# A change to a kernel

A Trainium2 kernel in Tile. Each change is traced through the code before it is run; then its result is given, and at the end why.

## The inputs

From the reference program:

~~~python
D_MODEL = 1024
BATCH = 1
SEQ = 1024
DEPTH = 1
MEM_LEN = 256
MIX_W = 512
N_BRANCH = 3
S5_GROUP_CH = 16
S5_GROUPS = MIX_W // S5_GROUP_CH
S5_STATE = 64
GLA_HEADS = 4
GLA_DK = 64
GLA_DV = 128
GLA_GATE_RANK = 16
GLA_TAU = 16.0
GLA_CHUNK = 64
ATT_GROUPS = ((128, 1), (512, 4), (2048, 16))
ATT_HEADS_PER_GROUP = 4
N_ATT_HEADS = ATT_HEADS_PER_GROUP * len(ATT_GROUPS)
ATT_HEAD_DIM = MIX_W // ATT_HEADS_PER_GROUP
ATT_BLOCK = 128
ALIBI_MAX_EXP = 8.0
X_HEADS = 4
X_HEAD_DIM = D_MODEL // X_HEADS
D_FF = 4 * D_MODEL
RMS_EPS = 1e-6
PROJ_WIDTHS = (MIX_W,
               GLA_HEADS * GLA_DK,
               GLA_HEADS * GLA_DK,
               GLA_HEADS * GLA_DV,
               GLA_GATE_RANK,
               GLA_HEADS * GLA_DV,
               N_ATT_HEADS * ATT_HEAD_DIM,
               N_ATT_HEADS * ATT_HEAD_DIM,
               N_ATT_HEADS * ATT_HEAD_DIM,
               N_BRANCH * D_MODEL)
D_IN = sum(PROJ_WIDTHS)
~~~

The reference program's inputs, by name, type and shape:

~~~text
x: float32 [1, 1024, 1024]
mem: float32 [1, 256, 1024]
g_mix: float32 [1, 1024]
w_in: float32 [1, 1024, 9744]
s5_a_re: float32 [1, 32, 64]
s5_a_im: float32 [1, 32, 64]
s5_log_step: float32 [1, 32]
s5_b_re: float32 [1, 32, 64, 16]
s5_b_im: float32 [1, 32, 64, 16]
s5_c_re: float32 [1, 32, 16, 64]
s5_c_im: float32 [1, 32, 16, 64]
s5_d: float32 [1, 512]
w_glu: float32 [1, 512, 512]
b_glu: float32 [1, 512]
w_gla_gate: float32 [1, 16, 256]
b_gla_gate: float32 [1, 256]
g_gla_out: float32 [1, 128]
w_branch: float32 [1, 3, 512, 1024]
w_out: float32 [1, 1024, 1024]
g_mem: float32 [1024]
g_cross: float32 [1, 1024]
w_xq: float32 [1, 1024, 1024]
w_xkv: float32 [1, 1024, 2048]
w_xo: float32 [1, 1024, 1024]
g_mlp: float32 [1, 1024]
w_up: float32 [1, 1024, 4096]
w_down: float32 [1, 4096, 1024]
g_final: float32 [1024]
~~~

## The kernel

This version passes the check below. Parts that the changes do not touch are left out, as marked.

~~~python
import math
from contextlib import ExitStack
import numpy as np
import concourse.bass as bass
import concourse.tile as tile
from concourse import mybir
F32 = mybir.dt.float32
F32R = mybir.dt.float32r
U8 = mybir.dt.uint8
AF = mybir.ActivationFunctionType
ALU = mybir.AluOpType
AX = mybir.AxisListType
PSUM = bass.MemoryType.PSUM
DRAM = bass.MemoryType.DRAM
P = 128
D = 1024
SEQ = 1024
NT = SEQ // P
KD = D // P
FF = 4096
MEM = 256
EPS = 1e-6
C_U, C_GQ, C_GK, C_GV, C_LR, C_AQ, C_AK, C_AV, C_GT = 0, 512, 768, 1024, 1536, 2064, 3600, 5136, 6672
LEVELS = (64, 32, 16, 8, 4, 2, 1)
DIL = (1, 4, 8)
L5 = 8
NCH = SEQ // L5
MW = 5
QS_POOL = 0
PR_ACT = 0
NI = 6
N_WARM = 14
GV_AT = 1
DEF2 = 4
OUT = (NT, P, KD, P)
NWAIT = 2
NSUB = 2
S5_SAVED = {"GTr": [4, 128], "GTi": [4, 128], "CLr": [576], "CLi": [576], "Tz": [8, 128], "ctab": [516], "stab": [516]}
MAGIC = 12582912.0
PI2 = (6.28125, 0.0019350051879882812, 2 * math.pi - 6.28125 - 0.0019350051879882812)
PI_IN = float(np.nextafter(np.float32(math.pi), np.float32(0)))
RATE = {"s5prep": 0.5, "s5a": 0.9, "gprep": 0.7, "gla": 1.0, "s5b": 1.0, "att": 0.8, "merge": 0.7, "tail": 1.8, "loadx": 0.1, "cross": 2.0, "cross2": 2.0, "norm1": 0.8, "norm2": 1.8, "yb": 0.8}
GLA_PRE = (0, 2, 4, 6, 8)
GLA_L0 = 4
GLA_SP = 2
GLA_LV = (0, 2, 4, 6)
GLA_OUT = (0, 2, 4, 5, 7, 9)
GLA_O1 = 4
GLA_PER = 16
GATES_EARLY = [(1, j) for j in range(4)] + [(0, j) for j in range(4)] + [(2, 0)]
MARKS = []
class Sides:
    def __init__(self):
        self.live = []
    def add(self, gen, rate):
        s = [gen, rate, 0.0]
        self.live.append(s)
        return s
    def tick(self, w=1.0):
        for s in list(self.live):
            s[2] += s[1] * w
            while s[2] >= 1.0 and s in self.live:
                s[2] -= 1.0
                self._step(s)
    def _step(self, s):
        try:
            next(s[0])
        except StopIteration:
            self.live.remove(s)
    def finish(self, s):
        while s in self.live:
            self._step(s)
def body(tc, I, out, dbg=None, stop=None):
    nc = tc.nc
    PE, V, S, G, SP = nc.tensor, nc.vector, nc.scalar, nc.gpsimd, nc.sync
    es = ExitStack()
    uid = [0]
    def T(pool, shape, tag, dt=F32, bufs=None):
        uid[0] += 1
        return pool.tile(shape, dt, tag=tag, name=f"{tag}_{uid[0]}", bufs=bufs)
    def tap(name, ap):
        if dbg is not None and name in dbg:
            SP.dma_start(dbg[name], ap)
    def pool(name, **kw):
        return tc.tile_pool(name=name, bufs=1, **kw)
    def open_pool(name, **kw):
        cm = pool(name, **kw)
        p = cm.__enter__()
        return p, lambda: cm.__exit__(None, None, None)
# ... lines 90 to 93 left out
    pm = es.enter_context(tc.tile_pool(name="pm", bufs=3, space=PSUM))
    pq = es.enter_context(tc.tile_pool(name="pq", bufs=5, space=PSUM))
    dr = es.enter_context(tc.tile_pool(name="dr", bufs=1, space=DRAM))
    es.enter_context(tc.manual_schedule())
    def mtile(shape):
        return T(pm, shape, "m")
    def qtile(shape):
        return T(pq, shape, "q")
    def tt(eng, o, a, b, op):
        return eng.tensor_tensor(out=o, in0=a, in1=b, op=op)
    def mul(o, a, b, eng=None):
        return tt(eng or V, o, a, b, ALU.mult)
    def add(o, a, b, eng=None):
        return tt(eng or V, o, a, b, ALU.add)
    def sub(o, a, b, eng=None):
        return tt(eng or V, o, a, b, ALU.subtract)
    def ts(o, a, s1, op0, s2=None, op1=None, eng=None):
        kw = {} if op1 is None else dict(op1=op1)
        return (eng or V).tensor_scalar(out=o, in0=a, scalar1=s1, scalar2=s2, op0=op0, **kw)
    def stt(o, a, s, b, op0, op1):
        return V.scalar_tensor_tensor(out=o, in0=a, scalar=s, in1=b, op0=op0, op1=op1)
    def act(o, a, f, **kw):
        return S.activation(o, a, f, **kw)
    def f(ap):
        return ap.bitcast(F32)
    def split(hi, lo, src):
        S.copy(hi, src)
        sub(lo, src, f(hi))
    last = [""]
    def mark(nm):
        if dbg is not None:
            MARKS.append((nm, last[0]))
    def mm(o, l, r, start=True, stop=True):
        i = PE.matmul(o, l, r, start=start, stop=stop)
        last[0] = i.ins.name if hasattr(i, 'ins') else getattr(i, 'name', '')
    npool, close_n = open_pool("n0", side="right")
    xs = []
    def p0_x(t, q):
        x = T(npool, [P, KD, P], "x", bufs=4)
        q.dma_start(x, I["x"][t])
        xs.append(x)
    p0_x(0, SP)
    gv = T(cst, [P, 5, KD], "gv")
    G.dma_start(gv, I["c_g"])
    ident = T(cst, [P, P], "ident")
    S.dma_start(ident, I["c_ident"])
    lmask = T(cst, [P, 7 * 64], "lmask", U8)
    mhalf = T(cst, [P, 8], "mhalf")
    V.memset(mhalf, -0.5)
# ... lines 143 to 149 left out
    def tr(o, a):
        n = a.shape[0]
        PE.transpose(o, a, ident[:n, :n])
    A_hi = T(slot, [P, KD * SEQ], "A_hi", F32R)
    A_lo = T(slot, [P, KD * SEQ], "A_lo", F32R)
    H = [a.rearrange("p (k n) -> p k n", k=KD) for a in (A_hi, A_lo)]
    H2 = [a.rearrange("p (h k n) -> p h k n", h=2, k=KD) for a in (A_hi, A_lo)]
    sides = Sides()
    state = {}
    blocks = []
    def plan(src):
        blocks.append(src if isinstance(src, list) else [src])
    def kp(ap):
        return ap.rearrange("(k p) c -> p k c", p=P)
    w_in = I["w_in"]
    def win(c0, n=256):
        plan(kp(w_in[:, c0:c0 + n]))
    for j in range(2):
        win(C_LR + 264 * j, 264)
    for c in (C_U, C_U + 256, C_GQ, C_GK):
        win(c)
    for i, (n, j) in enumerate(GATES_EARLY):
        if i == GV_AT:
            win(C_GV)
# ... lines 174 to 193 left out
    NB = FF // 256
# ... lines 195 to 199 left out
    HB = 1056
    class Stream:
        def __init__(self):
            self.i = 0
            self.n_load = 0
            self.raw = []
            self.hl = {}
            self.todo = []
            for x in range(3):
                if x == 2:
                    p0_x(1, SP)
                self.load()
            p0_x(2, SP)
            self.begin(0)
        def load(self):
            i, half = divmod(self.n_load, 2)
            self.n_load += 1
            if i >= len(blocks):
                return
            src = blocks[i]
            k, c = src[0].shape[1], sum(x.shape[2] for x in src)
            r = T(wp, [P, HB], "raw", bufs=3)
            v = r[:, :k // 2 * c].rearrange("p (k c) -> p k c", k=k // 2)
            a = 0
            for x in src:
                SP.dma_start(v[:, :, a:a + x.shape[2]], x[:, half * (k // 2):(half + 1) * (k // 2), :])
                a += x.shape[2]
            self.raw.append(r)
        def begin(self, i):
            if i >= len(blocks):
                return
            src = blocks[i]
            k, c = src[0].shape[1], sum(x.shape[2] for x in src)
            hi = T(wp, [P, 2 * HB], "whi", F32R, bufs=2)
            lo = T(wp, [P, 2 * HB], "wlo", F32R, bufs=2)
            self.hl[i] = (hi, lo, k, c)
            n = k * c
            for q in range(4):
                self.todo.append((hi[:, q * n // 4:(q + 1) * n // 4], lo[:, q * n // 4:(q + 1) * n // 4], q, n // 4))
        def tick(self):
            if self.todo:
                hi, lo, q, n = self.todo.pop(0)
                a = (q % 2) * n
                split(hi, lo, self.raw[0][:, a:a + n])
                if q % 2:
                    self.raw.pop(0)
                    self.load()
        def next(self, ahead=True):
            i = self.i
            self.i += 1
            while self.todo:
                self.tick()
            if ahead:
                self.begin(i + 1)
            hi, lo, k, c = self.hl.pop(i)
            return [x[:, :k * c].rearrange("p (k c) -> p k c", k=k) for x in (hi, lo)]
    ws = Stream()
    clock = [0.0, 0]
    TICK = 1280.0
    late = []
    def defer(fn, n=1):
        late.append((clock[1] + n, fn))
    def flush():
        while late:
            late.pop(0)[1]()
    def spend(ns):
        clock[0] += ns
        while clock[0] >= TICK:
            clock[0] -= TICK
            clock[1] += 1
            while late and late[0][0] <= clock[1]:
                late.pop(0)[1]()
            if clock[1] % 2 == 0:
                ws.tick()
            sides.tick()
    def gemm(ps, lhs, rhs, K):
        for k in range(K):
            lh, ll = lhs(k)
            rh, rl = rhs(k)
            n = 1
            for d in rh.shape[1:]:
                n *= d
            ns = max(107.0, n / 2.4)
            mm(ps, lh, rh, start=(k == 0), stop=False)
            mm(ps, lh, rl, start=False, stop=False)
            mm(ps, ll, rh, start=False, stop=(k == K - 1))
            if k < K - 1:
                spend(3 * ns)
        clock[0] += 3 * ns
    def both(fn):
        return lambda k: (fn(0, k), fn(1, k))
    def rstd(r, ss, n, width):
        ts(r, ss, 1.0 / n, ALU.mult, EPS, ALU.add, eng=G)
        tt(G, r, r, mhalf[:, :width], ALU.pow)
    def root_a(ss):
        n = ss[0].shape[1] // P
        ps = qtile([P, 4])
        for t in range(n):
            for i, a in enumerate(ss):
                mm(ps[:, t:t + 1], a[:, t * P:(t + 1) * P], ones[:, 0:1], start=(i == 0), stop=(i == len(ss) - 1))
        r = T(ev, [P, 4], "rs4", bufs=3)[:, :n]
        ts(r, ps[:, :n], EPS, ALU.add)
        tt(G, r, r, mhalf[:, :n], ALU.pow)
        return r
    def root_b(r, dg):
        n = r.shape[1]
        dg = dg.rearrange("p (t n) -> p t n", n=P)
        mul(dg, ident.unsqueeze(1).to_broadcast([P, n, P]), r.unsqueeze(2).to_broadcast([P, n, P]))
        ps = qtile([P, n * P])
        mm(ps, ones, dg.rearrange("p t n -> p (t n)"))
        return ps
    def tile_sq(p, x):
        sq = T(p, [P, KD, P], "sq", bufs=1 if p is not npool else 2)
        act(sq, x, AF.Square, scale=1.0 / 32)
        red = T(p, [P, P], "red", bufs=2)
        V.tensor_reduce(out=red, in_=sq.rearrange("p k n -> p n k"), op=ALU.add, axis=AX.X)
        return red
    def tile_scale(x, rs, g):
        for k in range(KD):
            stt(x[:, k, :], x[:, k, :], g[:, k:k + 1], rs, ALU.mult, ALU.mult)
    def tile_split(dst, x, t):
        for q in range(2):
            k = slice(4 * q, 4 * q + 4)
            split(dst[0][:, k, t * P:(t + 1) * P], dst[1][:, k, t * P:(t + 1) * P], x[:, k, :])
    gin, close_gin = open_pool("gin")
    gob = T(gin, [P, P], "gob")
    lm32 = T(npool, [P, 7 * 64], "lm32")
    wg = T(gin, [16, 256], "wg")
    bg = T(gin, [P, 2], "bg")
    hs = {}
    def p0_a(t):
        hs[t] = tile_sq(npool, xs[t])
    def p0_m(t):
        hs[t] = root_a([hs[t]])
    def p0_r(t):
        hs[t] = root_b(hs[t], T(npool, [P, P], "rs", bufs=2))
    def p0_s(t):
        tile_scale(xs[t], hs.pop(t), gv[:, 0])
    def p0_b(t):
        tile_split(H, xs[t], t)
    RG_d = T(dr, [P, NT, 512], "RG_d")
    U_d = T(dr, [P, 32, L5, 16], "U_d")
    GT_d = T(dr, [3, KD, P, SEQ], "GT_d")
    YB_d = [T(dr, [P, 4, SEQ], f"YB_d{x}", F32R) for x in range(2)]
    M1_d = T(dr, [KD, P, SEQ], "M1_d")
    s5_d = {n: [T(dr, [P] + w, f"{n}_d{q}") for q in range(4)] for n, w in S5_SAVED.items()}
    LR = T(gin, [P, NT, 16], "LR")
    def r_evac(j, t, ps):
        c0, n = (16, 248) if j == 0 else (0, 264)
        d0 = 0 if j == 0 else 248
        if j == 0:
            S.copy(LR[:, t, :], ps[:, 0:16])
        sg = T(ev, [P, 512], "e1", bufs=2)[:, :n]
        act(sg, ps[:, c0:c0 + n], AF.Sigmoid)
        rg = T(ev, [P, 512], "e2", bufs=2)[:, :n]
        mul(rg, ps[:, c0:c0 + n], sg)
        a = 0
        while a < n:
            b = min(n, a + P - (d0 + a) % P)
            o = (d0 + a) % P
            mul(rg[:, a:b], rg[:, a:b], gob[:, o:o + b - a], eng=G)
            a = b
        SP.dma_start(RG_d[:, t, d0:d0 + n], rg)
    rho = T(cst, [P, 16], "rho")
    def s5a(p, prm):
        N = 16
        def t_(n=N):
            return T(p, [P, n], f"s5t{uid[0]}")
        are, aim, lst, dD, i32, Br, Bi, Cr, Ci = prm
        yield
        D0 = T(p, [32, N, 16], "D0")
        mul(D0, dD.unsqueeze(2).to_broadcast([32, N, 16]), i32.unsqueeze(1).to_broadcast([32, N, 16]))
        step, er, th = t_(), t_(), t_()
        act(step, lst, AF.Exp)
# ... lines 374 to 382 left out
        n_, a_, b_ = t_(), t_(), t_()
        ts(n_, th, 1.0 / (2 * math.pi), ALU.mult, MAGIC, ALU.add)
        ts(n_, n_, MAGIC, ALU.subtract)
        stt(a_, n_, -PI2[0], th, ALU.mult, ALU.add)
        stt(a_, n_, -PI2[1], a_, ALU.mult, ALU.add)
        stt(a_, n_, -PI2[2], a_, ALU.mult, ALU.add)
        ts(a_, a_, PI_IN, ALU.min, -PI_IN, ALU.max)
        sn, cs = t_(), t_()
        act(sn, a_, AF.Sin)
        act(b_, a_, AF.Abs)
        yield
        ts(b_, b_, -1.0, ALU.mult, math.pi / 2, ALU.add)
        act(cs, b_, AF.Sin)
        yield
# ... lines 397 to 409 left out
        mul(x2, m1, aim)
        sub(ci, x1, x2)
        mul(ci, ci, dn)
        yield
        tmp1, tmp2 = T(p, [P, N, 4], "pw1"), T(p, [P, N, 4], "pw2")
        def cmul(dst, a, b, n):
            d, s1, s2 = slice(*dst), slice(*a), b
            w = [P, N, n]
            br = PWr[:, :, s2:s2 + 1].to_broadcast(w)
            bi = PWi[:, :, s2:s2 + 1].to_broadcast(w)
            t1, t2 = tmp1[:, :, :n], tmp2[:, :, :n]
            mul(t1, PWr[:, :, s1], br)
            mul(t2, PWi[:, :, s1], bi)
            sub(PWr[:, :, d], t1, t2)
            mul(t1, PWr[:, :, s1], bi)
            mul(t2, PWi[:, :, s1], br)
            add(PWi[:, :, d], t1, t2)
# ... lines 427 to 446 left out
        r2c, r2s, rc, rs = t_(), t_(), t_(), t_()
# ... lines 448 to 460 left out
        for qd in range(4):
# ... lines 462 to 465 left out
            def lamB(o, a, b, eng):
                mul(o, a[:, js, 7::-1].unsqueeze(3).to_broadcast(w4),
                    b[:, js, :].unsqueeze(2).to_broadcast(w4), eng=eng)
# ... lines 469 to 489 left out
            def lamC(o, a, b, eng):
                mul(o, a[:, js, :].unsqueeze(3).to_broadcast(w9),
                    b[:, js, :].unsqueeze(2).to_broadcast(w9), eng=eng)
            ct = T(p, [P, 4, 9, 16], "ct", bufs=2)
            lamC(CLr, PWr, Cr, V)
            lamC(ct, PWi, Ci, G)
            yield
            sub(CLr, CLr, ct)
            ct = T(p, [P, 4, 9, 16], "ct", bufs=2)
            lamC(CLi, PWr, Ci, V)
            lamC(ct, PWi, Cr, G)
            yield
            fl = lambda a: a.rearrange("p a b c -> p (a b c)")
            stt(fl(CLi), fl(CLi), -1.0, fl(ct), ALU.mult, ALU.subtract)
            G.dma_start(s5_d["CLr"][qd], fl(CLr))
            G.dma_start(s5_d["CLi"][qd], fl(CLi))
# ... lines 506 to 513 left out
            for s in range(L5):
                for x in range(2):
                    SP.dma_start(s5_d["Tz"][qd][s * 16:(s + 1) * 16, x::2, :],
                                 Kpad[x * 16:(x + 1) * 16, :, (7 - s) * 16:(7 - s) * 16 + 128])
            yield
# ... lines 519 to 522 left out
            V.tensor_copy(ctab[:, :, 1], rc[:, js])
            V.tensor_copy(stab[:, :, 1], rs[:, js])
            n = 1
            while n < NCH:
                d, a = slice(n + 1, 2 * n + 1), slice(1, n + 1)
                wb = [P, 4, n]
                bc, bs = (x[:, :, n:n + 1].to_broadcast(wb) for x in (ctab, stab))
                mul(ctab[:, :, d], ctab[:, :, a], bc)
                mul(x1[:, :, :n], stab[:, :, a], bs)
                sub(ctab[:, :, d], ctab[:, :, d], x1[:, :, :n])
                mul(stab[:, :, d], ctab[:, :, a], bs)
                mul(x1[:, :, :n], stab[:, :, a], bc)
# ... lines 535 to 544 left out
    def late_loads():
        G.dma_start(gob, I["g_gla_out"].partition_broadcast(P))
        yield
        G.dma_start(lm32, I["c_lmask"])
        G.dma_start(wg, I["w_gla_gate"])
        G.dma_start(bg, I["b_gla_gate"])
        yield
        G.dma_start(s5prm[0], I["s5_a_re"])
        G.dma_start(s5prm[1], I["s5_a_im"])
        yield
        for x in range(2):
            G.dma_start(s5prm[2][x * 64:(x + 1) * 64, :], I["s5_log_step"][x].partition_broadcast(64))
        yield
        G.dma_start(s5prm[3], I["s5_d"])
        G.dma_start(s5prm[4], I["c_id16"])
        yield
        for i, nm in enumerate(("s5_b_re", "s5_b_im", "s5_c_re", "s5_c_im")):
            G.dma_start(s5prm[5 + i], I[nm])
            yield
    lload = late_loads()
    wps = mtile([P, 512])
    for i in range(N_WARM):
        mm(wps[:, :P], ones, ones)
    p0_a(0)
    p0_m(0)
    p0_r(0)
    p0_s(0)
    ws.tick()
    ws.tick()
    p0_x(3, SP)
    p0_b(0)
    ws.tick()
    ws.tick()
    w01 = [ws.next()]
    p0_a(1)
    p0_m(1)
    p0_r(1)
    p0_s(1)
    ws.tick()
    ws.tick()
    p0_a(2)
    p0_m(2)
    def p1_gemm(t, j):
        w = w01[j]
        ps = mtile([P, 264])
        gemm(ps, both(lambda x, k: H[x][:, k, t * P:(t + 1) * P]), both(lambda x, k: w[x][:, k, :]), KD)
        r_evac(j, t, ps)
    next(lload)
    for t in range(NT):
        p1_gemm(t, 0)
        if t == 0:
            w01.append(ws.next(ahead=False))
        if t + 3 < NT:
            p0_a(t + 3)
        if t + 3 < NT:
            p0_m(t + 3)
        if t + 2 < NT:
            p0_r(t + 2)
        if t + 1 < NT:
            p0_b(t + 1)
        if t + 2 < NT:
            p0_s(t + 2)
        if t + 4 < NT:
            p0_x(t + 4, SP)
        if t < NI:
            p1_gemm(t, 1)
        next(lload, None)
    ws.begin(2)
    for _ in lload:
        pass
    V.tensor_copy(lmask, lm32)
    close_n()
    s5ap, close_s5a = open_pool("s5a", side="right")
    sd_s5a = sides.add(s5a(s5ap, s5prm), RATE["s5prep"])
    for t in range(NI, NT):
        for _ in range(4 // (NT - NI)):
            ws.tick()
        p1_gemm(t, 1)
    tap("hT_hi", f(A_hi))
    def fm(w, evac, rhs, nf=2, nh=2, K=KD, width=512, mid=None):
        for h in range(nh):
            for fi in range(nf):
                if h == 1 and fi == 0 and mid is not None:
                    mid()
                ps = mtile([P, width])
                gemm(ps, both(lambda x, k: w[x][:, k, fi * P:(fi + 1) * P]), both(lambda x, k: rhs(x, k, h)), K)
                evac(fi, h, ps)
    def fmH(w, evac):
        fm(w, evac, lambda x, k, h: H[x][:, k, h * 512:(h + 1) * 512])
    def tm(w, evac, lhs, n=256, K=KD, nt=NT, pre=None):
        for t in range(nt):
            if pre is not None:
                pre(t)
            ps = mtile([P, n])
            gemm(ps, both(lambda x, k: lhs(x, k, t)), both(lambda x, k: w[x][:, k, :]), K)
            evac(t, ps)
    alt = [0]
    def cp(o, a):
        alt[0] ^= 1
        if alt[0]:
            S.copy(o, a)
        else:
            V.tensor_copy(o, a)
    def s5b(p, GH):
        got = [{} for _ in range(5)]
        def load(qd, names):
            if qd > 3:
                return
            for n in names:
                two = n in ("Ut", "ctab", "stab")
                t = got[qd][n] = T(p, [P, 8, P] if n == "Ut" else [P] + S5_SAVED[n], n, bufs=2 if two else 1)
                G.dma_start(t, U_d[:, 8 * qd:8 * qd + 8].rearrange("p g s c -> p g (s c)") if n == "Ut" else s5_d[n][qd])
# ... lines 657 to 661 left out
        for qd in range(4):
# ... lines 663 to 673 left out
            SS = []
            for l in ("GTr", "GTi"):
                o = qtile([P, 4, P])
                for j in range(4):
                    for x in range(2):
                        mm(o[x * 64:(x + 1) * 64, j, :], cur[l][:, j, x * 64:(x + 1) * 64], Ug[:, 2 * j + x, :])
                SS.append(o)
                yield
            Sr, Si = SS
# ... lines 683 to 691 left out
            mul(Vi, Si, c1)
            sub(Vi, Vi, vb)
            yield
            load(qd + 1, ("GTr", "GTi"))
            for v in (Vr, Vi):
                for j in range(4):
                    V.tensor_tensor_scan(out=v[:, j, :], data0=rho[:, j0 + j:j0 + j + 1].to_broadcast([P, NCH]),
                                         data1=v[:, j, :], initial=0.0, op0=ALU.mult, op1=ALU.add)
                yield
            load(qd + 1, ("ctab", "stab"))
# ... lines 702 to 716 left out
            CL = [cur[n].rearrange("p (a b) -> p a b", a=4) for n in ("CLr", "CLi")]
# ... lines 718 to 738 left out
    def gla_prep(p, B):
        LRT = [T(ev, [16, 512], "e1", bufs=2) for q in range(2)]
# ... lines 741 to 780 left out
    def gla(p, B, GQ, GK, GV):
# ... lines 782 to 785 left out
        def tpair(tp, base):
            sl = slice(tp * 256, (tp + 1) * 256)
            b, q_, k_ = B[:, :, sl], GQ[:, :, sl], GK[:, :, sl]
            s = {}
            def at(tick, fn):
                ev_list.append((base + tick, len(ev_list), fn))
            def e0():
                s["Qe"] = T(p, [P, 2, 256], "Qe", bufs=2)
                s["Ke"] = T(p, [P, 2, 256], "Ke")
                s["dp"] = T(ev, [P, 512], "e1", bufs=2).rearrange("p (h n) -> p h n", h=2)
                act(s["Qe"], b, AF.Exp, scale=1.0 / 16)
                bb = b.rearrange("p h (t n) -> p h t n", n=P)
                sub(s["Ke"].rearrange("p h (t n) -> p h t n", n=P), bb[:, :, :, P - 1:P].to_broadcast([P, 2, 2, P]), bb)
                mul(s["dp"], q_, k_, eng=G)
            def e1():
                mul(s["Qe"], s["Qe"], q_)
                act(s["Ke"], s["Ke"], AF.Exp, scale=1.0 / 16)
            def e2():
                Ke = s["Ke"]
                mul(Ke[:, 1, :], Ke[:, 1, :], k_[:, 1, :], eng=G)
                mul(Ke[:, 0, :], Ke[:, 0, :], k_[:, 0, :])
            def e3():
                s["dg"] = dg = qtile([P, 4, 2])
                pst = s["pst"] = qtile([P, 4, P])
                for t in range(2):
                    for hp in range(2):
                        mm(dg[:, t * 2 + hp, :], s["dp"][:, hp, t * P:(t + 1) * P], hsum)
                for t in range(2):
                    for hp in range(2):
                        tr(pst[:, t * 2 + hp, :], s["Ke"][:, hp, t * P:(t + 1) * P])
            def e4():
                s["KeT"] = T(p, [P, 4, P], "KeT", bufs=2)
                S.copy(s["KeT"], s["pst"])
                s["ST"] = T(p, [P, 8, P], "ST", bufs=2)
                mul(s["ST"], s["dg"].rearrange("p a x -> p (a x)").unsqueeze(2).to_broadcast([P, 8, P]),
                    ident.unsqueeze(1).to_broadcast([P, 8, P]))
            for i, fn in enumerate((e0, e1, e2, e3, e4)):
                at(GLA_PRE[i], fn)
            def level(li, Hh, l0):
# ... lines 825 to 827 left out
                def ea():
                    E = r["E"] = T(p, [P, 2, 256], "E", bufs=2)
                    ev_ = r["ev"] = E.rearrange("p h (b x n) -> p h b x n", x=2, n=Hh)
                    ref = bv[:, :, :, 0, Hh - 1:Hh].to_broadcast([P, 2, nb, Hh])
                    sub(ev_[:, :, :, 1, :], bv[:, :, :, 1, :], ref, eng=G)
                    sub(ev_[:, :, :, 0, :], ref, bv[:, :, :, 0, :])
                    act(E, E, AF.Exp, scale=1.0 / 16)
                def eb():
                    E = r["E"]
                    Kt = r["Kt"] = T(p, [P, 2, 256], "Kt", bufs=2)
                    Qt = r["Qt"] = gla_st["Qt"][li % 2]
                    mul(Kt[:, 1, :], E[:, 1, :], k_[:, 1, :], eng=G)
                    mul(Kt[:, 0, :], E[:, 0, :], k_[:, 0, :])
                    for x in range(2):
                        o = slice(x * 64, (x + 1) * 64)
                        qv = q_.rearrange("p h (b x n) -> p h b x n", x=2, n=Hh)[o, :, :, 1, :]
                        mul(Qt[o, :, x, :].rearrange("p h (b n) -> p h b n", n=Hh), r["ev"][o, :, :, 1, :], qv)
                def ec():
                    ps = r["pl"] = qtile([P, 8, 64])
                    for t in range(2):
                        for hp in range(2):
                            a = t * 2 + hp
                            mm(ps[:, 2 * a:2 * a + 2, :], r["Kt"][:, hp, t * P:(t + 1) * P],
                               r["Qt"][:, hp, :, t * 64:(t + 1) * 64])
                def ed():
                    n1 = 64 // Hh
                    V.copy_predicated(
                        s["ST"].rearrange("p h (b x n) -> p h b x n", x=2, n=Hh)[:, :, :, 1, :],
                        lmask[:, li * 64:(li + 1) * 64].rearrange("p (b n) -> p b n", n=Hh).unsqueeze(1).to_broadcast([P, 8, n1, Hh]),
                        r["pl"].rearrange("p h (b n) -> p h b n", n=Hh))
# ... lines 858 to 865 left out
                def oa():
                    po = r["po"] = qtile([P, 4, P])
                    for hp in range(2):
                        mm(po[:, 2 * hp:2 * hp + 2, :], s["Qe"][:, hp, t * P:(t + 1) * P], St[:, hp, :, :], stop=False)
                        for h in (2 * hp, 2 * hp + 1):
                            mm(po[:, h, :], s["ST"][:, t * 4 + h, :], GV[:, tg, h * P:(h + 1) * P], start=False, stop=(h % 2 == 1))
                    pu = r["pu"] = qtile([P, 2, P])
                    for hp in range(2):
                        for x in range(2):
                            h = 2 * hp + x
                            mm(pu[x * 64:(x + 1) * 64, hp, :], s["KeT"][:, t * 2 + hp, x * 64:(x + 1) * 64], GV[:, tg, h * P:(h + 1) * P])
                def ob():
                    rg = r["rg"] = T(p, [P, 512], "rg")
                    SP.dma_start(rg, RG_d[:, tg, :])
                    for hp in range(2):
                        for x in range(2):
                            o = slice(x * 64, (x + 1) * 64)
                            stt(St2[o, hp, x, :], St[o, hp, x, :], eEnd[o, hp, tg:tg + 1], r["pu"][o, hp, :], ALU.mult, ALU.add)
                    st = r["st"] = T(ev, [P, 8], "gst", bufs=2)
                    jk = T(ev, [P, 512], "e1", bufs=2)
                    for h in range(4):
                        act(jk[:, h * P:(h + 1) * P], r["po"][:, h, :], AF.Square, accum_out=st[:, h:h + 1])
                    rstd(st[:, 4:8], st[:, 0:4], P, 4)
                def oc():
                    o1 = r["o1"] = T(ev, [P, 4, P], "e2", bufs=2)
                    mul(o1, r["po"], r["st"][:, 4:8].unsqueeze(2).to_broadcast([P, 4, P]))
                def od():
                    o2 = r["o1"].rearrange("p h d -> p (h d)")
                    mul(o2, o2, r["rg"], eng=G)
                def oe():
                    pt = r["pt"] = qtile([P, 4, P])
                    for h in range(4):
                        tr(pt[:, h, :], r["o1"][:, h, :])
                def of():
                    hi = T(p, [P, 4, P], "sp_hi", F32R)
                    lo = T(p, [P, 4, P], "sp_lo", F32R)
                    split(hi, lo, r["pt"])
                    for x, y in enumerate((hi, lo)):
                        G.dma_start(YB_d[x][:, :, tg * P:(tg + 1) * P], y)
# ... lines 905 to 913 left out
        for tick, _, fn in ev_list:
# ... lines 915 to 918 left out
    def u_evac(j):
        ub = T(gin, [P, 16, L5, 16], "GK" if j else "GQ")
        def fn(s, ps):
            cp(ub[:, :, s, :], ps.rearrange("p (g c) -> p g c", c=16))
            if s == L5 - 1:
                SP.dma_start(U_d[:, 16 * j:16 * (j + 1)], ub)
        return fn
# ... lines 926 to 929 left out
    GQ = T(gin, [P, 2, SEQ], "GQ")
    GK = T(gin, [P, 2, SEQ], "GK")
    GV = T(gin, [P, NT, 512], "GV")
    GB = T(gin, [P, 2, SEQ], "B")
    fmH(ws.next(), lambda fi, h, ps: act(GQ[:, fi, h * 512:(h + 1) * 512], ps, AF.Copy, scale=0.125))
    fmH(ws.next(), lambda fi, h, ps: S.copy(GK[:, fi, h * 512:(h + 1) * 512], ps))
    def gate_evac(n, j):
        def fn(fi, h, ps):
            o = T(ev, [P, 512], "e3", bufs=3)
            cp(o, ps)
            SP.dma_start(GT_d[n, 2 * j + fi, :, h * 512:(h + 1) * 512], o)
        return fn
# ... lines 942 to 951 left out
    def p2():
# ... lines 953 to 958 left out
        GH = state["GH"] = [T(ghp, [P, 4, SEQ], f"GH{x}", F32R) for x in range(2)]
# ... lines 960 to 975 left out
    YA = [T(ypool, [P, 4, SEQ], f"YA{x}", F32R) for x in range(2)]
    def glu_evac(fi, h, ps):
        sl = slice(h * 512, (h + 1) * 512)
        sg = T(ev, [P, 512], "e1", bufs=2)
        act(sg, ps, AF.Sigmoid, bias=bgl[:, fi:fi + 1])
        y = T(ev, [P, 512], "e2", bufs=2)
        add(y, f(GH[0][:, fi, sl]), f(GH[1][:, fi, sl]))
        mul(y, y, sg)
        defer(lambda: split(YA[0][:, fi, sl], YA[1][:, fi, sl], y))
    fm(ws.next(), glu_evac, lambda x, k, h: GH[x][:, k, h * 512:(h + 1) * 512], nf=4, K=4)
    tap("YA_hi", f(YA[0]))
    def yb_load():
        for k in range(4):
            for x in range(2):
                G.dma_start(GH[x][:, k, :], YB_d[x][:, k, :])
                yield
# ... lines 992 to 994 left out
    LOOK = 3
    def branch(n, j, Y, src, dst, sig=None):
        flush()
        seq = [(fi, h) for h in range(2) for fi in range(4)]
# ... lines 999 to 1027 left out
    def dst0(fi, h, ps, lg, m):
        m0 = state["m0", fi, h] = T(ypool, [P, 512], "m0", bufs=8)
        mul(m0, ps, lg)
    def dst1(j):
        def dst(fi, h, ps, lg, m):
            o = T(ev, [P, 512], "e2", bufs=2)
            mul(o, ps, lg)
            add(o, o, state["m0", fi, h], eng=G)
            SP.dma_start(M1_d[4 * j + fi, :, h * 512:(h + 1) * 512], o)
        return dst
# ... lines 1038 to 1050 left out
    def perm(ap, d):
        return ap if d == 1 else ap.rearrange("p (r m) -> p m r", r=d)
    def nat(ap, d):
        return ap if d == 1 else ap.rearrange("p (m r) -> p m r", r=d)
# ... lines 1055 to 1080 left out
        def stB(h, b):
            pr, kb, n = res[h, b]
            ps = qtile([P, 2, P])
            for i in range(n):
                tr(ps[:, i, :], pr[:, i * P:(i + 1) * P])
            pt = T(apool, [P, 2, P], "pt", bufs=2)
            S.copy(pt[:, :n, :], ps[:, :n, :])
            res[h, b] = (pt, kb, n)
        def stC(h, b):
            pt, kb, n = res.pop((h, b))
            if b % 4 == 0:
                oacc[0] = qtile([P, 512])
            po = oacc[0][:, (b % 4) * P:(b % 4 + 1) * P]
            for i in range(n):
                mm(po, v[:, kb + i, h * P:(h + 1) * P], pt[:, i, :], start=(i == 0), stop=(i == n - 1))
            if b % 4 == 3:
                cp(O[:, h, (b - 3) * P:(b + 1) * P], oacc[0])
# ... lines 1098 to 1112 left out
    def merge(ip, O):
# ... lines 1114 to 1116 left out
        for g in range(3):
            d = DIL[g]
            L = T(opool, [16, 2, P], f"L{g}")
# ... lines 1120 to 1131 left out
        N = [16, P]
# ... lines 1133 to 1136 left out
        def nv(g, w):
            d = DIL[g]
            return Lt[g][:, w, :] if d == 1 else Lt[g][:, w, :].rearrange("a (r m) -> a m r", r=d)
        def nn(t, g):
            d = DIL[g]
            return t if d == 1 else t.rearrange("a (m r) -> a m r", r=d)
# ... lines 1143 to 1160 left out
        def wload(u):
            h, c = units[u]
            wbs[u] = []
            for g in range(3):
                w = T(opool, [P, 256], f"wb{g}", bufs=2)
                SP.dma_start(w, W_d[ip][g][h * 8 + 2 * c:h * 8 + 2 * c + 2, :].rearrange("a n -> (a n)").partition_broadcast(P))
                wbs[u].append(w)
# ... lines 1168 to 1176 left out
            def ov(g):
                d = DIL[g]
                return O[g][:, h, :].rearrange("p (r m) -> p m r", r=d)[:, c * (256 // d):(c + 1) * (256 // d), :]
# ... lines 1180 to 1187 left out
    QS = -(float(P) ** -0.5)
    def att_side(ip, g, h, q, k, v, O, Os, st):
        yield from att(ip, g, h, q, k, v, O, st)
# ... lines 1191 to 1195 left out
    for ip in range(2):
        Os_prev, Os = Os, []
        for g in range(3):
            d = DIL[g]
            st = T(apool, [P, 2, 2, 8], "st", bufs=2)
            def qk_block(h):
# ... lines 1202 to 1205 left out
                qk = T(apool, [P, 2, SEQ], "qk", bufs=2)
                def fn(fi, h, ps):
                    if d == 1:
                        o, i_ = qk[:, fi, h * 512:(h + 1) * 512], ps
                    else:
                        m = 512 // d
                        o = qk[:, fi, :].rearrange("p (r m) -> p r m", r=d)[:, :, h * m:(h + 1) * m]
                        i_ = ps.rearrange("p (m r) -> p r m", r=d)
                    if fi:
                        cp(o, i_)
                    else:
                        act(o, i_, AF.Copy, scale=QS)
                fmH(ws.next(), fn)
                return qk
            def vl(x, kk, b):
                if g == 0:
                    return H[x][:, kk, b * P:(b + 1) * P]
                if g == 1:
                    r, bb = b // 2, b % 2
                    return H[x][:, kk, bb * 512 + r:(bb + 1) * 512:4]
                return H[x][:, kk, b::8]
            qk = qk_block(0)
            if prev is not None:
                sides.finish(prev)
                if g == 0:
                    sd_mg = sides.add(merge(ip - 1, Os_prev), RATE["merge"])
            v = T(apool, [P, NT, 256], "av")
            tm(ws.next(), lambda b, ps: cp(v[:, b, :], ps), vl)
            if sd_mg is not None and g > 0:
                sides.finish(sd_mg)
            O = T(o0pool if g == 0 else opool, [P, 2, SEQ], f"O{g}", bufs=2 if g == 0 else 1)
            Os.append(O)
            if g == 0:
                O0s.append(O)
            prev = sides.add(att_side(ip, g, 0, qk[:, 0, :], qk[:, 1, :], v, O, None, st), RATE["att"])
            qk = qk_block(1)
# ... lines 1242 to 1245 left out
    def load_x(X):
        for t in range(NT):
            S.dma_start(X[:, t], I["x"][t])
            yield
    def p4():
# ... lines 1251 to 1253 left out
        xp, state["close_x"] = open_pool("xp")
        state["X"] = X = T(xp, [P, NT, KD, P], "X")
        state["sd_x"] = sides.add(load_x(X), RATE["loadx"])
        yield from merge(1, Os)
# ... lines 1258 to 1260 left out
        YC = state["YC"] = [T(yp, [P, 4, SEQ], f"YC{x}", F32R) for x in range(2)]
        for h in range(2):
            for k in range(4):
                sl = slice(h * 512, (h + 1) * 512)
                split(YC[0][:, k, sl], YC[1][:, k, sl], O0s[k // 2][:, k % 2, sl])
                if k % 2:
                    yield
        close_o0()
    sd_mg = sides.add(p4(), RATE["tail"])
    for j in (1, 2, 3):
        fmH(ws.next(), gate_evac(2, j))
    while "YC" not in state:
        sides._step(sd_mg)
    mark("br2")
    YC, X, close_y, close_x = (state[x] for x in ("YC", "X", "close_y", "close_x"))
    tap("YC_hi", f(YC[0]))
    def m_src(j):
        def src(fi, h):
            m = T(ev, [P, 512], f"e{1 + fi % 2}", bufs=2)
            SP.dma_start(m, M1_d[4 * j + fi, :, h * 512:(h + 1) * 512])
            return m
        return src
    def dst2(j):
        def dst(fi, h, ps, lg, m):
            mul(lg, ps, lg)
            add(m, lg, m, eng=G)
            defer(lambda: split(H2[0][:, h, 4 * j + fi, :], H2[1][:, h, 4 * j + fi, :], m), DEF2)
        return dst
    for j in range(2):
        branch(2, j, YC, m_src(j), dst2(j))
    sides.finish(sd_mg)
    sides.finish(state["sd_x"])
    flush()
    tap("MG_hi", f(A_hi))
    close_y()
    mark("w_out")
    kvpool, close_kv = open_pool("kv")
    KT = [T(kvpool, [P, 4, MEM], f"kv{x}") for x in range(2)]
    VM = [T(kvpool, [P, D], f"kv{2 + x}") for x in range(2)]
    mpool, close_m = open_pool("mem")
    MT = [T(mpool, [P, KD, MEM], f"MT{x}", F32R) for x in range(2)]
    def mem_norm():
        for t in range(2):
            x = T(mpool, [P, KD, P], "x")
            G.dma_start(x, I["mem"][t])
            yield
            red = tile_sq(mpool, x)
            yield
            rs = root_a([red])
            yield
            yield
            rs = root_b(rs, red)
            yield
            tile_scale(x, rs, gv[:, 1])
            yield
            tile_split(MT, x, t)
            yield
    sd_mem = sides.add(mem_norm(), 0.2)
    SCN = 1.0 / 32
    def tn(ap):
        return ap.rearrange("p (t n) -> p t n", n=P)
    def residual(a, b, d, ps, SS):
        c = X[:, a // P:b // P, d, :]
        add(c, c, tn(ps))
        if d == 0:
            act(tn(SS[:, a:b]), c, AF.Square, scale=SCN)
            return
        q = T(ev, [P, 512], "e3", bufs=3)[:, :b - a]
        act(tn(q), c, AF.Square, scale=SCN)
        add(SS[:, a:b], SS[:, a:b], q, eng=G)
    def res_gemm(nb, pieces, rhs, SS, last, ready=None):
        for j in range(nb):
            w = ws.next()
            for pi, (a, b) in enumerate(pieces):
                for fi in range(2):
                    if j == 0 and ready is not None:
                        ready(pi, fi)
                    ps = mtile([P, b - a])
                    gemm(ps, both(lambda x, k: w[x][:, k, fi * P:(fi + 1) * P]), both(lambda x, k: rhs(x, k, pi)), KD)
                    residual(a, b, 2 * j + fi, ps, SS)
                if j == nb - 1:
                    last(pi)
    def norms(pieces, SS, RS, g, got):
        for pi, (a, b) in enumerate(pieces):
            while got["in"] <= pi:
                yield
            for _ in range(NWAIT):
                yield
            rs = root_a([SS[:, a:b]])
            yield
            yield
            rs = root_b(rs, SS[:, a:b])
            yield
            S.copy(RS[:, a:b], rs)
            for d in range(KD):
                h = T(ev, [P, 512], f"e{1 + d % 2}", bufs=2)[:, :b - a]
                stt(tn(h), X[:, a // P:b // P, d, :], g[:, d:d + 1], tn(RS[:, a:b]), ALU.mult, ALU.mult)
                o = slice(a % 512, a % 512 + b - a)
                hi, lo = (x[:, a // 512, d, o] for x in H2)
                S.copy(hi, h)
                sub(lo, h, f(hi), eng=G if d % NSUB else V)
                yield
            got["out"] = pi + 1
    HALVES = [(0, 512), (512, 1024)]
    THIRDS = [(0, 512), (512, 768), (768, 1024)]
    def got_piece(got):
        def fn(pi):
            got["in"] = pi + 1
        return fn
    SS1 = T(mpool, [P, SEQ], "SS")
    RS1 = T(mpool, [P, SEQ], "RS")
    got1 = {"in": 0, "out": 0}
    sd_n = sides.add(norms(HALVES, SS1, RS1, gv[:, 2], got1), RATE["norm1"])
    res_gemm(4, HALVES, lambda x, k, pi: H2[x][:, pi, k, :], SS1, got_piece(got1))
    sides.finish(sd_mem)
    mark("norm1")
    mark("xkv")
    for j in range(4):
        fm(ws.next(), lambda fi, h, ps: cp(KT[j // 2][:, 2 * (j % 2) + fi, :], ps), lambda x, k, h: MT[x][:, k, :], nh=1, width=MEM)
    for j in range(4):
        tm(ws.next(), lambda t, ps: cp(VM[t][:, 256 * j:256 * (j + 1)], ps),
           lambda x, k, t: MT[x][:, k, t * P:(t + 1) * P], nt=2)
    close_m()
# ... lines 1384 to 1386 left out
    QX = [T(cpool, [P, 8, 512], f"qx{x}") for x in range(2)]
    OX = []
    SC = 1.0 / 16
    cross = {"done": 0}
    def cross_attention():
        units = [(p, h) for p in range(4) for h in range(4)]
        KS = [a[:, :8 * MEM].rearrange("p (k m) -> p k m", k=8) for a in (A_hi, A_lo)]
        VS = [a[:, 8 * MEM:16 * MEM].rearrange("p (t d) -> p t d", t=2) for a in (A_hi, A_lo)]
        qs, sc, pr_, pt_, po_ = {}, {}, {}, {}, {}
        def ksplit(h):
            split(*(x[:, 2 * h:2 * h + 2, :] for x in KS), KT[h // 2][:, 2 * (h % 2):2 * (h % 2) + 2, :])
        def vsplit(n):
            t, c = n % 2, slice(n // 2 * 512, n // 2 * 512 + 512)
            split(*(x[:, t, c] for x in VS), VM[t][:, c])
        def qsplit(u):
            if u >= len(units):
                return
            p, h = units[u]
            t = T(kvpool, [P, 2, 2, MEM], f"kv{u % 3}", F32R)
            hi, lo = t[:, 0], t[:, 1]
            q = QX[p // 2][:, 2 * h:2 * h + 2, p % 2 * 256:(p % 2 + 1) * 256]
            (G if QS_POOL else S).tensor_copy(hi, q) if QS_POOL else S.copy(hi, q)
            sub(lo, q, f(hi), eng=G)
            qs[u] = (hi, lo)
        def cA(u):
            p, h = units[u]
            qh, ql = qs.pop(u)
            ps = qtile([P, 2, MEM])
            for t in range(2):
                for i in range(2):
                    a = slice(t * P, (t + 1) * P)
                    kh, kl = (x[:, 2 * h + i, :] for x in KS)
                    mm(ps[:, t, :], qh[:, i, a], kh, start=(i == 0), stop=False)
                    mm(ps[:, t, :], qh[:, i, a], kl, start=False, stop=False)
                    mm(ps[:, t, :], ql[:, i, a], kh, start=False, stop=(i == 1))
            sc[u] = ps
        def cS(u):
            ps = sc[u]
            st = T(ev, [P, 4, 2], "cst", bufs=4)
            V.tensor_reduce(out=st[:, 0, :], in_=ps, op=ALU.max, axis=AX.X)
            ts(st[:, 1, :], st[:, 0, :], -SC, ALU.mult)
            sc[u] = ps, st
        def cE(u):
            ps, st = sc.pop(u)
            pr = T(ev, [P, 2, MEM], "e3", bufs=3)
            for t in range(2):
                act(pr[:, t, :], ps[:, t, :], AF.Exp, scale=SC, bias=st[:, 1, t:t + 1], accum_out=st[:, 2, t:t + 1])
            pr_[u] = pr, st
        def cS2(u):
            pr, st = pr_[u]
            V.reciprocal(st[:, 3, :], st[:, 2, :])
            for t in range(2):
                if PR_ACT:
                    act(pr[:, t, :], pr[:, t, :], AF.Copy, scale=st[:, 3, t:t + 1])
                else:
                    ts(pr[:, t, :], pr[:, t, :], st[:, 3, t:t + 1], ALU.mult)
        def cB(u):
            pr, _ = pr_.pop(u)
            ps = qtile([P, 2, 256])
            for i in range(2):
                for t in range(2):
                    tr(ps[:, i, t * P:(t + 1) * P], pr[:, t, i * P:(i + 1) * P])
            pt_[u] = [T(ev, [P, 2, 256], nm, F32R, bufs=n) for nm, n in (("e2", 2), ("e1", 2))]
            split(*pt_[u], ps)
        def cC(u):
            p, h = units[u]
            ph, pl = pt_.pop(u)
            po = qtile([P, 2, 256])
            for dd in range(2):
                for i in range(2):
                    vh, vl = (x[:, i, h * 256 + dd * P:h * 256 + (dd + 1) * P] for x in VS)
                    mm(po[:, dd, :], vh, ph[:, i, :], start=(i == 0), stop=False)
                    mm(po[:, dd, :], vh, pl[:, i, :], start=False, stop=False)
                    mm(po[:, dd, :], vl, ph[:, i, :], start=False, stop=(i == 1))
            po_[u] = po
# ... lines 1462 to 1488 left out
        yield
        def stage(fn, u):
            if 0 <= u < len(units):
                fn(u)
# ... lines 1493 to 1504 left out
    def begin_cross():
        cross["side"] = sides.add(cross_attention(), RATE["cross"])
# ... lines 1507 to 1510 left out
    def ready(pi, fi):
        cross["side"][1] = RATE["cross2"]
        while cross["done"] < (2, 3, 4)[pi]:
            sides._step(cross["side"])
        if pi == 0 and fi == 0:
            mark("xo")
# ... lines 1517 to 1519 left out
    def last_xo(pi):
        if pi == 0:
            state["sd_n2"] = sides.add(norms(THIRDS, SS2, T(kvpool, [P, SEQ], "kv0"), gv[:, 3], got2), RATE["norm2"])
        got2["in"] = pi + 1
# ... lines 1524 to 1531 left out
    def up(j):
        a = [T(fpool, [P, 2, SEQ], f"ac{x}", F32R, bufs=2) for x in range(2)]
        def evac(fi, h, ps):
            r = T(ev, [P, 512], "e1", bufs=2)
            act(r, ps, AF.Relu)
            mul(r, r, r)
            sl = slice(h * 512, (h + 1) * 512)
            defer(lambda: split(a[0][:, fi, sl], a[1][:, fi, sl], r))
        fm(ws.next(), evac, lambda x, k, h: H2[x][:, h, k, :],
           mid=(lambda: sides.finish(sd_n2)) if j == 0 else None)
        acts[j] = a
    SS3 = T(kvpool, [P, SEQ], "kv1")
    RS3 = T(kvpool, [P, SEQ], "kv2")
    def store(t, q, n, eng):
        k = slice(q, q + n)
        eng.dma_start(out[t][:, k, :], X[:, t, k, :])
# ... lines 1548 to 1601 left out
def _consts():
# ... lines 1603 to 1623 left out
    return {"c_ident": np.eye(P, dtype=np.float32), "c_lmask": lm.reshape(P, 7 * 64), "c_bias": bias,
            "c_id16": np.tile(np.eye(16, dtype=np.float32), (2, 1))}
def _layout(inp):
    a = {k: np.asarray(v) for k, v in inp.items()}
    sq = {k: (v[0] if v.shape[0] == 1 else v) for k, v in a.items()}
    for k in ("s5_a_re", "s5_a_im"):
        sq[k] = sq[k].reshape(16, 128).T
    sq["s5_log_step"] = sq["s5_log_step"].reshape(16, 2).T
    for k in ("s5_b_re", "s5_b_im"):
        sq[k] = sq[k].reshape(16, 128, 16).transpose(1, 0, 2)
    for k in ("s5_c_re", "s5_c_im"):
        sq[k] = sq[k].reshape(16, 2, 16, 64).transpose(1, 3, 0, 2).reshape(128, 16, 16)
# ... lines 1636 to 1639 left out
        sq[k] = sq[k].reshape(-1, P, KD, P).transpose(0, 3, 2, 1)
# ... lines 1641 to 1643 left out
def kernel(**inputs):
# ... lines 1645 to 1648 left out
    for name, a in _layout(inputs).items():
        arrays[f"in_{name}_dram"] = a
        args[name] = nc.dram_tensor(f"in_{name}_dram", a.shape, mybir.dt.from_np(a.dtype), kind="ExternalInput").ap()
    out = nc.dram_tensor("out_0_dram", OUT, F32, kind="ExternalOutput").ap()
# ... lines 1653 to 1657 left out
~~~

## The check

Each version is built for the chip and then run in the instruction-level simulator with its race detector on. The run must end, and the outputs must be finite and agree with the reference within bounds. A version can fail by a data race, a semaphore race, a deadlock, NaN or inf, wrong values, a read of memory that it has not written, or a refusal by the build. The simulator fills memory that was never written with NaN and refuses most reads of bytes that still belong to an earlier tile. Tile gives a tile its slot at its first write; tiles of one tag take their slots in the order in which the code first writes them, while other ready work may be reordered; a deadlock over slots is found when the kernel is built. The race detector takes semaphore waits and drains, with what follows from them, as order. Queue order serves between TensorE's matmuls and transposes, except in the row-tile case below; on another engine it does not order a compute instruction's write after an earlier compute instruction's read, whatever the distance. It also counts as data races, when nothing orders them, two engines on one PSUM bank and 32-partition quadrant, reads included; two matmuls from different row tiles of one tiling mode into one bank and quadrant; and two Pool instructions in which different Q7 cores both read or both write the same 16 partitions, the cores being counted from each operand's start partition. A wait on an engine's compute instruction covers its earlier compute instructions. Most reads of SBUF or PSUM bytes last written under another tensor's name are refused, padding included.

## Change 1, to the kernel above

~~~diff
--- before.py
+++ after.py
@@ -116,9 +116,9 @@
         return S.activation(o, a, f, **kw)
     def f(ap):
         return ap.bitcast(F32)
-    def split(hi, lo, src):
+    def split(hi, lo, src, eng=None):
         S.copy(hi, src)
-        sub(lo, src, f(hi))
+        sub(lo, src, f(hi), eng=eng)
     last = [""]
     def mark(nm):
         if dbg is not None:
@@ -236,11 +236,11 @@
             n = k * c
             for q in range(4):
                 self.todo.append((hi[:, q * n // 4:(q + 1) * n // 4], lo[:, q * n // 4:(q + 1) * n // 4], q, n // 4))
-        def tick(self):
+        def tick(self, eng=None):
             if self.todo:
                 hi, lo, q, n = self.todo.pop(0)
                 a = (q % 2) * n
-                split(hi, lo, self.raw[0][:, a:a + n])
+                split(hi, lo, self.raw[0][:, a:a + n], eng)
                 if q % 2:
                     self.raw.pop(0)
                     self.load()
@@ -308,15 +308,17 @@
         ps = qtile([P, n * P])
         mm(ps, ones, dg.rearrange("p t n -> p (t n)"))
         return ps
-    def tile_sq(p, x):
-        sq = T(p, [P, KD, P], "sq", bufs=1 if p is not npool else 2)
+    def tile_sq(p, x, g, n=1):
+        sq = T(p, [P, KD, P], "sq", bufs=n)
         act(sq, x, AF.Square, scale=1.0 / 32)
         red = T(p, [P, P], "red", bufs=2)
         V.tensor_reduce(out=red, in_=sq.rearrange("p k n -> p n k"), op=ALU.add, axis=AX.X)
+        mul(x, x, g.unsqueeze(2).to_broadcast([P, KD, P]), eng=G)
         return red
-    def tile_scale(x, rs, g):
-        for k in range(KD):
-            stt(x[:, k, :], x[:, k, :], g[:, k:k + 1], rs, ALU.mult, ALU.mult)
+    def tile_scale(x, rs):
+        for q in range(2):
+            c = x[:, 4 * q:4 * q + 4, :]
+            mul(c, c, rs.unsqueeze(1).to_broadcast([P, 4, P]))
     def tile_split(dst, x, t):
         for q in range(2):
             k = slice(4 * q, 4 * q + 4)
@@ -328,13 +330,13 @@
     bg = T(gin, [P, 2], "bg")
     hs = {}
     def p0_a(t):
-        hs[t] = tile_sq(npool, xs[t])
+        hs[t] = tile_sq(npool, xs[t], gv[:, 0], 2)
     def p0_m(t):
         hs[t] = root_a([hs[t]])
     def p0_r(t):
         hs[t] = root_b(hs[t], T(npool, [P, P], "rs", bufs=2))
     def p0_s(t):
-        tile_scale(xs[t], hs.pop(t), gv[:, 0])
+        tile_scale(xs[t], hs.pop(t))
     def p0_b(t):
         tile_split(H, xs[t], t)
     RG_d = T(dr, [P, NT, 512], "RG_d")
@@ -565,50 +567,49 @@
     wps = mtile([P, 512])
     for i in range(N_WARM):
         mm(wps[:, :P], ones, ones)
-    p0_a(0)
-    p0_m(0)
-    p0_r(0)
-    p0_s(0)
-    ws.tick()
-    ws.tick()
-    p0_x(3, SP)
-    p0_b(0)
-    ws.tick()
-    ws.tick()
-    w01 = [ws.next()]
-    p0_a(1)
-    p0_m(1)
-    p0_r(1)
-    p0_s(1)
-    ws.tick()
-    ws.tick()
-    p0_a(2)
-    p0_m(2)
     def p1_gemm(t, j):
         w = w01[j]
         ps = mtile([P, 264])
         gemm(ps, both(lambda x, k: H[x][:, k, t * P:(t + 1) * P]), both(lambda x, k: w[x][:, k, :]), KD)
         r_evac(j, t, ps)
-    next(lload)
+    p0_a(0)
+    ws.tick()
+    p0_m(0)
+    ws.tick()
+    p0_r(0)
+    p0_s(0)
+    p0_x(3, SP)
+    p0_b(0)
+    ws.tick()
+    ws.tick()
+    p0_a(1)
+    w01 = [ws.next()]
+    ws.tick()
+    ws.tick()
+    gemms = []
     for t in range(NT):
-        p1_gemm(t, 0)
-        if t == 0:
+        gemms += [(t, j) for j in range(2 if t < NI else 1)]
+    plan1 = {}
+    def at(i, fn, t):
+        plan1.setdefault(max(i, 0), []).append((fn, t))
+    for t in range(1, NT):
+        c = min(gemms.index((t, 0)), 2 * NI) - (t > 2)
+        if t > 1:
+            at(c - 4, p0_a, t)
+        at(c - 2, p0_m, t)
+        at(c - 1, p0_r, t)
+        at(c - 1, p0_s, t)
+        at(c - 1, p0_b, t)
+        if t + 3 < NT:
+            at(c, lambda x: p0_x(x, SP), t + 3)
+    for i, (t, j) in enumerate(gemms):
+        for fn, x in plan1.get(i, []):
+            fn(x)
+        if i == 1:
             w01.append(ws.next(ahead=False))
-        if t + 3 < NT:
-            p0_a(t + 3)
-        if t + 3 < NT:
-            p0_m(t + 3)
-        if t + 2 < NT:
-            p0_r(t + 2)
-        if t + 1 < NT:
-            p0_b(t + 1)
-        if t + 2 < NT:
-            p0_s(t + 2)
-        if t + 4 < NT:
-            p0_x(t + 4, SP)
-        if t < NI:
-            p1_gemm(t, 1)
-        next(lload, None)
+        p1_gemm(t, j)
+        if j == 0:
+            next(lload, None)
     ws.begin(2)
     for _ in lload:
         pass
@@ -1304,14 +1305,14 @@
             x = T(mpool, [P, KD, P], "x")
             G.dma_start(x, I["mem"][t])
             yield
-            red = tile_sq(mpool, x)
+            red = tile_sq(mpool, x, gv[:, 1])
             yield
             rs = root_a([red])
             yield
             yield
             rs = root_b(rs, red)
             yield
-            tile_scale(x, rs, gv[:, 1])
+            tile_scale(x, rs)
             yield
             tile_split(MT, x, t)
             yield
~~~

### Trace

1. The diff, hunk by hunk.
 - `split` and `Stream.tick` gain `eng`, which reaches `sub(lo, ...)`.
 - `tile_sq` takes `g` and `n`. It sets the `sq` bufs from `n` and adds a Pool multiply of `x` in place by broadcast `g`.
 - `tile_scale` becomes two Vector multiplies of [128,4,128] by the PSUM row `rs`.
 - `p0_a` and `p0_s` pass the new arguments.
 - The phase-1 prologue is reordered. `p1_gemm` moves up, the bare `next(lload)` goes, and `gemms`, `plan1` and `at` drive the loop. Tags touched: `x` (4), `red` (2), `sq` (2), `rs` (2), `rs4` (3), `q` (5), `m` (3), `whi`/`wlo` (2), `raw` (3).
 - `mem_norm` follows the new signatures.

2. `split(hi, lo, src, eng=None)`: does any caller now pass something unexpected? The printed callers pass three positional values, some through `*`. `tick` passes `eng`, which is None at every printed `ws.tick()` and at `self.tick()`. `sub` then uses `eng or V`, which is Vector as before. The text emitted there is identical.

3. `tile_sq`: does the square see `x` already scaled by `g`? `act(sq, x, AF.Square, ...)` comes before `mul(x, x, g..., eng=G)` in the code. The write after the read crosses engines on one tile, and Tile derives that dependency from the access history. `g` is `gv[:, 0]`, [128,8], unsqueezed to [128,8,1] and broadcast to [128,8,128]. `gv` is filled by `G.dma_start(gv, I["c_g"])` long before. All operands are SBUF, legal for Pool, and input and output start at partition 0, so each Q7 core stays on its own partitions. The RMS sum is unchanged.

4. `tile_scale`: `rs` is the `root_b` tile, `qtile([P, n * P])` with n = 1, so [128,128]. `rs.unsqueeze(1).to_broadcast([P, 4, P])` matches `c`. Vector may take one tensor input from PSUM, as the Trainium skill's "PSUM — Partial Sum Buffer" allows, and the other input is SBUF. The result is x·g·rs, the old product up to rounding. For memory, `tile_sq(mpool, x, gv[:, 1])` gives n = 1, the same `sq` bufs as before, and `root_b(rs, red)` still has a 128-wide `dg`.

5. The loop plan by hand. `gemms` holds (0,0),(0,1),...,(5,0),(5,1) at 0..11, then (6,0) at 12 and (7,0) at 13. The values of c:
 - t=1: c=2; m at 0, r/s/b at 1, x(4) at 2.
 - t=2: c=4; a at 0, m at 2, r/s/b at 3, x(5) at 4.
 - t=3: c=6-1=5; a at 1, m at 3, r/s/b at 4, x(6) at 5.
 - t=4: c=7; a at 3, m at 5, r/s/b at 6, x(7) at 7.
 - t=5: c=9; a at 5, m at 7, r/s/b at 8.
 - t=6: c=11; a at 7, m at 9, r/s/b at 10.
 - t=7: min(13,12)-1=11; a at 7, m at 9, r/s/b at 10.

 Is H split before each gemm needs it? (1,0) at 2 against b(1) at 1; (2,0) at 4 against 3; (4,0) at 8 against 6; (6,0) at 12 and (7,0) at 13 against 10. Each precedes.

6. Do `xs[t]` and the slots exist in time? At 7 the list is x(7), m(5), a(6), a(7) in insertion order, so `xs[7]` is appended before a(7). x(4) at 2 reuses x0's slot after b(0). x(5) at 4 follows b(1) at 1, x(6) at 5 follows b(2) at 3, and x(7) at 7 follows b(3) at 4. For `red`, two slots: a(2) at 0 takes red0's, whose m(0) is done; a(3) at 1 takes red1's after m(1) at 0; a(4) at 3 takes red2's after m(2) at 2; a(6) takes red4's after m(4) at 5; a(7) takes red5's after m(5), which stands earlier in list 7. `rs4` has at most two live (m(6), m(7) at 9) of three. No slot wait points forwards.

7. Stream order. Four ticks before `ws.next()` complete block 0, with loads after ticks 2 and 4. `begin(1)` takes the second `whi`/`wlo` slots. Two more ticks run, and the rest is drained by `ws.next(ahead=False)` at i == 1, before `p1_gemm(0, 1)` reads `w01[1]`. `ws.begin(2)` comes after gemm (7,0), the last reader of `w01[0]`. The closure `p1_gemm` reads `w01` only when called, after its assignment.

8. The removed `next(lload)`: what did that call issue? `lload = late_loads()` only creates a generator, and nothing in it runs until the first `next`. Its first segment is `G.dma_start(gob, I["g_gla_out"].partition_broadcast(P))`. The old code ran it before `for t in range(NT)`. In the new code the only advance in the loop is
 `p1_gemm(t, j)` / `if j == 0:` / `next(lload, None)`,
 which stands after the gemm call.

9. Who reads `gob` first? `p1_gemm(0, 0)` ends with `r_evac(0, 0, ps)`, with c0, n = 16, 248 and d0 = 0. The while loop runs a=0, b=128, o=0, issuing `mul(rg[:, 0:128], rg[:, 0:128], gob[:, 0:128], eng=G)`. Then a=128, b=248, o=0 reads `gob[:, 0:120]`. Both are traced at i=0, before the generator has started.

10. Could another line fill `gob`? It is allocated by `T(gin, [P, P], "gob")`, and the only printed write is in `late_loads`. No lines are left out between `lload = late_loads()` and the loop, and the gaps between the allocation and there lie inside the `s5a` function, which has not run. Could Tile move the DMA in front of the read? Dependencies follow trace order: the later DMA would be a write after that read, so it is held behind it. The read has no producer at all, and the tile has not even received a slot, since a slot comes at the first write.

11. The other generator loads: `lm32` is read after the drain `for _ in lload: pass`, and `wg`, `bg` and `s5prm` are used later still. Only `gob` is hit. From i=1 on, `r_evac(1, 0)` would have found it, since the first `next` comes after gemm (0,0).

12. Weighing. Scaling, slots, stream order and H splits hold. The `gob` read at the first Pool multiply of `r_evac` precedes any write on every schedule, so it should be reported as a read of unwritten memory. If the read were let through, NaN would go to `RG_d`, but the refusal comes earlier. A build-time complaint about the slotless tile would be the same fault seen sooner. Deciding code inside `_layout` and `gla` is left out and does not bear on this. The forecast is failure by a read of never-written bytes.

Verdict before the run: it reads memory that it has not written, or goes out of bounds (chance of passing: 3 in 100).

### Result

The version read memory that it had not written, or went out of bounds.

~~~text
RuntimeError: Attempt to read data for sbuf tensor gob_18_114 (id: 23) accessed memory that's uninitialized
~~~

## Trying a fix

Steps 8 to 10 found this fault: `gob_18_114` in the message is the [P, P] tile `gob` that `r_evac(0, 0, ps)` reads before its DMA in `late_loads` is issued. The repair is to advance `lload` once before the first gemm.

~~~diff
--- before.py
+++ after.py
@@ -603,4 +603,5 @@
         if t + 3 < NT:
             at(c, lambda x: p0_x(x, SP), t + 3)
+    next(lload)
     for i, (t, j) in enumerate(gemms):
         for fn, x in plan1.get(i, []):
~~~

The `gob` DMA is now traced before the first `r_evac`, so Tile makes the Pool multiply wait for it. The remaining eight segments of `late_loads` fit the eight `j == 0` advances. No tile or slot is added. The reordered prologue and the Pool multiply in `tile_sq` had not been checked in the simulator past this fault, so a hidden ordering fault is the remaining risk; the traces of steps 5 to 7 make it small. Chance of passing: 91 in 100.

The patched version passed the check.

The run confirms that one advance of `lload` before the gemm loop gives `gob` its load before the first read, and that no other fault shows in the check; the patched version was not run on a chip. The patch cures the fault. It restores one removed line and gives up none of the new plan, `tile_scale` or the Pool multiply.

## Why change 1 failed

The stated check refuses most reads of bytes that were never written, this Pool multiply's among them, and dependencies follow the order in which the code is traced, so a load traced later cannot feed an earlier read. Before the change, the bare `next(lload)` ahead of `for t in range(NT)` protected the multiply. On a chip (not run) the code would be harmful too: the first gate columns sent to `RG_d` would be multiplied by whatever those SBUF bytes held.

The trace in hindsight. The forecast was right, by the true cause. Steps 8 and 9 decided it: the removed advance, then the first reader of `gob`. Step 5 recounts correctly (c = 2, 4, 5, 7, 9, 11, 11), and so do the `r_evac` bounds 128 and 248. Step 6's count for `rs4` holds too: each earlier m is followed by its r before the next m, and only m(6) and m(7), both at 9, are live together until 10. Step 10 claims more than the print shows when it places every gap inside `s5a`: `s5prm` is used by `late_loads` and made in a line left out, so the last gap before `late_loads` may hold code outside that function. The message confirms that no such line filled `gob`. The patched version keeps the reordered plan, `tile_scale` and the Pool multiply, and its pass settles the doubts on slots and H splits for the simulator. The remark on a build-time complaint was a guess.

To carry over. When a change reorders a prologue that advances a generator of loads, list what each removed `next` issued and find the first reader of those bytes in the new order.
